# A change to a kernel

A Trainium2 kernel in Tile. Each change is traced through the code before it is run; then its result is given, and at the end why.

## The inputs

From the reference program:

~~~python
D_MODEL = 2048
BATCH = 1
SEQ = 256
DEPTH = 1
DEC_BATCH = 8
DEC_SEQ = 1
PAST_LEN = 2048
PAGE_SIZE = 128
POOL_WINDOWS = (2, 4, 8, 16)
N_POOL_GROUPS = len(POOL_WINDOWS)
POOL_GROUP_DIM = D_MODEL // 8
POOL_DIM = N_POOL_GROUPS * POOL_GROUP_DIM
POOL_BUF = max(POOL_WINDOWS) - 1
GDN_HEAD_DIM = 128
GDN_HEADS = D_MODEL // GDN_HEAD_DIM
GDN_DIM = GDN_HEADS * GDN_HEAD_DIM
QKV_DIM = 3 * GDN_DIM
CONV_WIDTH = 4
CONV_BUF = CONV_WIDTH - 1
CHUNK = 64
D_FF = -(-8 * D_MODEL // (3 * 256)) * 256
PLE_DIM = 256
EPS = 1e-6
POOL_OFF = 0
QKV_OFF = POOL_OFF + POOL_DIM
Z_OFF = QKV_OFF + QKV_DIM
A_OFF = Z_OFF + GDN_DIM
B_OFF = A_OFF + GDN_HEADS
GP_OFF = B_OFF + GDN_HEADS
GG_OFF = GP_OFF + D_MODEL
IN_COLS = GG_OFF + D_MODEL
kernel_name = "pool_gdn_gated_hybrid_step"
_drawn_inputs = setup_inputs
def setup_inputs(seed: int = 0) -> dict:
    key = jax.random.key(seed)
    ks = jax.random.split(key, 24)
    nrm = lambda k, s, sc: jax.random.normal(k, s, jnp.float32) * sc
    L = DEPTH
    u = jax.random.uniform(ks[10], (L, GDN_HEADS), jnp.float32)
    dt = jnp.exp(u * (math.log(0.1) - math.log(1e-3)) + math.log(1e-3))
    return {
        "x_prompt": nrm(ks[0], (BATCH, SEQ, D_MODEL), 1.0),
        "x_sample": nrm(ks[1], (DEC_BATCH, DEC_SEQ, D_MODEL), 1.0),
        "p_prompt": nrm(ks[2], (L, BATCH, SEQ, PLE_DIM), 1.0),
        "p_sample": nrm(ks[3], (L, DEC_BATCH, DEC_SEQ, PLE_DIM), 1.0),
        "state_pool": nrm(ks[4], (L, DEC_BATCH, POOL_BUF, POOL_DIM), 1.0),
        "state_conv": nrm(ks[5], (L, DEC_BATCH, CONV_BUF, QKV_DIM), 1.0),
        "state_ssm": nrm(ks[6], (L, DEC_BATCH, GDN_HEADS, GDN_HEAD_DIM, GDN_HEAD_DIM), 0.1),
        "norm_mix": 1.0 + nrm(ks[7], (L, D_MODEL), 0.02),
        "w_in": nrm(ks[8], (L, D_MODEL, IN_COLS), D_MODEL ** -0.5),
        "pool_w": nrm(ks[9], (L, N_POOL_GROUPS, POOL_GROUP_DIM, POOL_GROUP_DIM), POOL_GROUP_DIM ** -0.5),
        "pool_scale": 1.0 + nrm(ks[11], (L, POOL_DIM), 0.02),
        "conv_w": nrm(ks[12], (L, CONV_WIDTH, QKV_DIM), CONV_WIDTH ** -0.5),
        "a_log": jnp.log(jax.random.uniform(ks[13], (L, GDN_HEADS), jnp.float32, 1.0, 16.0)),
        "dt_bias": dt + jnp.log(-jnp.expm1(-dt)),
        "gdn_norm": 1.0 + nrm(ks[14], (L, GDN_HEAD_DIM), 0.02),
        "w_pool_up": nrm(ks[15], (L, POOL_DIM, D_MODEL), POOL_DIM ** -0.5),
        "w_gdn_up": nrm(ks[16], (L, GDN_DIM, D_MODEL), GDN_DIM ** -0.5),
        "w_o": nrm(ks[17], (L, D_MODEL, D_MODEL), D_MODEL ** -0.5),
        "norm_ffn": 1.0 + nrm(ks[18], (L, D_MODEL), 0.02),
        "w_gate_up": nrm(ks[19], (L, D_MODEL, 2 * D_FF), D_MODEL ** -0.5),
        "w_down": nrm(ks[20], (L, D_FF, D_MODEL), D_FF ** -0.5),
        "w_ple": nrm(ks[21], (L, PLE_DIM, D_MODEL), PLE_DIM ** -0.5),
        "w_ple_gate": nrm(ks[22], (L, D_MODEL, D_MODEL), D_MODEL ** -0.5),
        "norm_final": 1.0 + nrm(ks[23], (D_MODEL,), 0.02),
    }
def setup_inputs(seed=0):
    import zlib
    import numpy as np
    out = dict(_drawn_inputs(seed))
    spreads = {}
    factors = {'pool_scale': 6.626, 'gdn_norm': 8.0, 'norm_ffn': 4.567, 'norm_final': 2.884}
    for name, (base, spread) in spreads.items():
        noise = np.random.default_rng([zlib.crc32(name.encode()), seed]).standard_normal(out[name].shape)
        drawn = base * np.exp(spread * noise) if base else spread * noise
        out[name] = __import__('jax').numpy.asarray(drawn.astype(out[name].dtype))
    for name, factor in factors.items():
        out[name] = (out[name] * factor).astype(out[name].dtype)
    return out
~~~

## The kernel

This version passes the check below. Parts that the changes do not touch are left out, as marked.

~~~python
from contextlib import ExitStack
import concourse.bass as bass
import concourse.tile as tile
from concourse import mybir
from concourse.masks import make_identity
from concourse._compat import with_exitstack
F32 = mybir.dt.float32
F32R = mybir.dt.float32r
AF = mybir.ActivationFunctionType
ALU = mybir.AluOpType
AX = mybir.AxisListType
P = 128
TP = 256
NS = 8
NT = TP + NS
D = 2048
KT = D // P
H = 16
HD = 128
DFF = 5632
EPS = 1e-6
# ... lines 22 to 39 stand in the diff
        return None if ap is None else self.boxed(ap)
    def boxed(self, ap):
        dims = [tuple(d) for d in ap.ap]
        n = ap.tensor.name
        if "DRam" in type(ap.tensor).__name__ or len(dims) < 2:
            hi = ap.offset + sum(st * (k - 1) for st, k in dims)
            return n, 0, 1, ap.offset, hi + 1, None
        ps, np_ = dims[0]
        ps = ps or 1
        p0, lo = divmod(ap.offset, ps)
        hi = lo + sum(st * (k - 1) for st, k in dims[1:])
        return n, p0, p0 + np_, lo, hi + 1, dims
    def ready(self, b):
        t = 0.0
        for p0, p1, lo, hi, at in self.w.get(b[0], ()):
# ... lines 55 to 68 left out
    def cost(self, i, ins, out):
        kind, eng = type(i).__name__, str(i.engine).split(".")[-1]
        n = max([self.free(b) for b in ins + out if b] + [1])
        if kind == "InstMatmult":
            n = self.free(ins[0])
            mode = (i.tile_size, i.tile_position)
            r = "float32r" in str(i.ins[0].dtype)
            if i.is_transpose:
                t = max(n * 0.8333 + 2, 60)
            elif r:
                t = max(n * 0.4514 + 2.5, 107)
# ... lines 80 to 107 stand in the diff
            self.bb = self.nc.cur_bb.bb
        lst = self.nc.cur_bb.bb.instructions
        done = 0.0
        for k in range(self.seen, len(lst)):
            i = lst[k]
            eng = str(i.engine).split(".")[-1]
            if eng not in self.T or type(i).__name__.startswith("Bass"):
                continue
            ins = [b for b in map(self.box, i.ins) if b]
            out = [b for b in map(self.box, i.outs) if b]
            at = max([self.T[eng], floor] + [self.ready(b) for b in ins])
# ... lines 119 to 127 stand in the diff
                    self.wrote(b, end)
                if not store:
                    done = max(done, end)
                continue
            held, more = self.cost(i, ins, out)
            self.T[eng] = at + held
            end = at + held + more
# ... lines 135 to 139 left out
class Step:
    def __init__(self, ctx, tc, ins, outs):
# ... lines 142 to 144 left out
        ps = bass.MemoryType.PSUM
        self.cp = ctx.enter_context(tc.tile_pool(name="cp", bufs=1))
        self.big = ctx.enter_context(tc.tile_pool(name="big", bufs=6))
        self.wp = ctx.enter_context(tc.tile_pool(name="wp", bufs=4))
        self.ev = ctx.enter_context(tc.tile_pool(name="ev", bufs=4))
        self.accp = ctx.enter_context(tc.tile_pool(name="accp", bufs=4, space=ps))
# ... lines 151 to 168 stand in the diff
        return len(self.nc.cur_bb.bb.instructions)
    def pin(self):
        ins = self.nc.cur_bb.bb.instructions
        for k in range(self.npin, len(ins)):
            i = ins[k]
            e = str(i.engine)
            if type(i).__name__.startswith("Bass"):
# ... lines 176 to 187 left out
    def now(self):
        return self.model.T["PE"]
    def behind(self):
        T = self.model.T
# ... lines 192 to 200 stand in the diff
        if isinstance(c, tuple):
            return False, c[0]
        if c < -1:
# ... lines 204 to 209 stand in the diff
    def tick(self):
        self.note()
        for gen in list(self.paced):
            n = self.skip.get(id(gen), 1) - 1
            self.skip[id(gen)] = n
# ... lines 215 to 257 stand in the diff
    def e1(self, name, w=NT):
        return self.ev.tile([P, 16 + NT], F32, tag="e1", name=self.nm(name), bufs=8)[:, :w]
    def nm(self, s):
        self.n += 1
        return f"{s}_{self.n}"
    def B(self, name, dt=F32):
        return self.big.tile([P, KT * NT], dt, tag="B", name=self.nm(name))
    def B3(self, name, dt=F32):
# ... lines 266 to 272 stand in the diff
    def sub(self, out, a, b, eng=None):
        (eng or self.nc.vector).tensor_tensor(out=out, in0=a, in1=b, op=ALU.subtract)
    def mul(self, out, a, b, eng=None):
        (eng or self.nc.vector).tensor_tensor(out=out, in0=a, in1=b, op=ALU.mult)
    def stt(self, out, a, s, b, op0=ALU.mult, op1=ALU.add):
        self.nc.vector.scalar_tensor_tensor(out=out, in0=a, scalar=s, in1=b, op0=op0, op1=op1)
    def ts(self, out, a, s1, s2=None, op0=ALU.mult, op1=None, eng=None):
        kw = {} if op1 is None else {"op1": op1}
        (eng or self.nc.vector).tensor_scalar(out=out, in0=a, scalar1=s1, scalar2=s2, op0=op0, **kw)
    def act(self, out, a, f, **kw):
        self.nc.scalar.activation(out, a, f, **kw)
    def copy(self, out, a):
        self.nc.scalar.activation(out, a, AF.Copy)
    def scl(self, out, a, s):
        self.nc.scalar.activation(out, a, AF.Identity, scale=s)
    def dma(self, out, in_):
        self.nc.sync.dma_start(out, in_)
    def fast(self, out, in_):
        self.nc.scalar.dma_start(out, in_)
    def mm(self, out, lhsT, rhs, start=True, stop=True):
        self.nc.tensor.matmul(out, lhsT, rhs, start=start, stop=stop)
    def tr(self, out, in_):
        k = in_.shape[0]
        self.nc.tensor.transpose(out=out, in_=in_, identity=self.ident[:k, :k])
    def split(self, hi, lo, src):
        self.copy(hi, src)
        self.sub(lo, src, hi.bitcast(F32))
    def powr(self, out, in_, e):
        n = in_.shape[1]
        t = self.mhalf if e < 0 else self.phalf
        self.nc.gpsimd.tensor_tensor(out=out, in0=in_, in1=t[: in_.shape[0], :n], op=ALU.pow)
    def stream(self):
        i = self.i
        w_in = i["w_in"][0]
        def cols(src, r0, K, c0, n=512):
            for c in range(c0, c0 + n, 256):
                for k in range(0, K, KB):
                    yield src, r0 + k, min(KB, K - k), c, 256
        def wide(src, K, c0):
            for k in range(0, K, 2):
# ... lines 313 to 319 stand in the diff
                    yield from wi(1024 + part * D + hg * 512)
        yield from wi(9248)
        yield from wi(9248 + 512)
        yield from wi(9248 + 1024)
        yield from wi(0)
        yield from wi(512)
        yield from wi(11296)
# ... lines 327 to 346 left out
    def wload(self):
        a = next(self.strm, None)
        if a is None:
            return
        src, k0, nk, c0, n = a
        raw = self.wp.tile([P, 1024], F32, tag="wr", name=self.nm("wr"), bufs=3)[:, :nk * n]
        raw = raw.rearrange("p (k c) -> p k c", c=n)
        self.note()
        self.nc.sync.dma_start(raw, src[k0 * P:(k0 + nk) * P, c0:c0 + n].rearrange("(k p) c -> p k c", p=P))
        self.note(self.splits[-3] if len(self.splits) > 2 else 0.0)
        self.raws.append((raw, nk, n))
    def wsplit(self):
        self.note()
        raw, nk, n = self.raws.pop(0)
# ... lines 361 to 370 stand in the diff
                self.wload()
                if not self.raws:
                    break
            self.wsplit()
        while len(self.raws) < self.LD:
            n = len(self.raws)
            self.wload()
            if len(self.raws) == n:
                break
        return self.pre.pop(0)
# ... lines 381 to 393 stand in the diff
                        l = wl[:, kk, m * P:(m + 1) * P]
                        self.mm(accs[m], h, xh[:, k], start=(k == 0), stop=False)
                        self.mm(accs[m], h, xl[:, k], start=False, stop=False)
                        self.mm(accs[m], l, xh[:, k], start=False, stop=(k == K - 1))
                        if kk == 1 and nk > 2:
                            self.tick()
                    if k0 + nk == K:
                        evac(m0 + m, accs[m])
                    self.tick()
    def consts(self):
        nc, cp, i = self.nc, self.cp, self.i
# ... lines 405 to 412 left out
    def consts2(self):
        nc, cp, i = self.nc, self.cp, self.i
# ... lines 415 to 447 left out
        self.g_mix = lambda k: self.nm_col[:, k:k + 1]
    def params2(self):
        nc, i = self.nc, self.i
        rows = self.e4("prow")[:41, :P]
        for r, (nm, n) in zip((0, 16, 32, 40), (("norm_ffn", 16), ("norm_final", 16),
                                                ("pool_scale", 8), ("gdn_norm", 1))):
            src = i[nm] if len(i[nm].shape) == 1 else i[nm][0]
            self.dma(rows[r:r + n, :], src.rearrange("(k p) -> k p", p=P))
        yield -1
        pp = self.ps("prm")
        self.tr(pp[:, :41], rows)
        yield -1
        pc = self.cp.tile([P, 41], F32, name="pcol")
        nc.vector.tensor_copy(pc, pp[:, :41])
        self.g_ffn = lambda k: pc[:, k:k + 1]
        self.g_fin = lambda k: pc[:, 16 + k:17 + k]
        self.p_sc = lambda k: pc[:, 32 + k:33 + k]
        self.g_gdn = pc[:, 40:41]
    def conv_load(self):
        nc, i = self.nc, self.i
        self.crow = self.e4("crow")[:96, :2 * P].rearrange("r (j p) -> r j p", j=2)
        for j in range(2):
            self.dma(self.crow[:, j, :], i["conv_w"][0, 2 * j:2 * j + 2].rearrange("i (t p) -> (i t) p", p=P))
    def conv_state(self):
        nc, cp, i, o = self.nc, self.cp, self.i, self.o
        st = i["state_conv"][0]
        yield -9
        cpz = self.ps("cw")
        for j in range(2):
            self.tr(cpz[:, j * 96:(j + 1) * 96], self.crow[:, j, :])
        load = lambda r: self.dma(rows[r], st[:, r, :].rearrange("b (t p) -> t b p", p=P))
        rows = [self.e4("crows")[:48, :1024].rearrange("t (b p) -> t b p", b=NS)]
        load(0)
        yield -1
        self.cw = cp.tile([P, 4, 48], F32, name="cw")
        nc.vector.tensor_copy(self.cw.rearrange("p i t -> p (i t)"), cpz[:, :192])
        self.spre = cp.tile([P, 48, NS], F32, name="spre")
        yield -4
        for r in range(3):
            if r < 2:
                rows.append(self.e4("crows")[:48, :1024].rearrange("t (b p) -> t b p", b=NS))
                load(r + 1)
            p = self.ps("cst")[:, :384].rearrange("p (b t) -> p b t", b=NS)
            for b in range(NS):
                self.tr(p[:, b], rows[r][:, b])
            yield -1
            w = self.cw[:, r].unsqueeze(2).broadcast_to([P, 48, NS])
            pv = p.rearrange("p b t -> p t b")
            if r == 0:
                self.mul(self.spre, pv, w)
            else:
                tmp = self.e4("cstt")[:, :384].rearrange("p (t b) -> p t b", b=NS)
                self.mul(tmp, pv, w)
                self.add(self.spre, self.spre, tmp)
            if r < 2:
                yield -3
        self.dma(o["conv_s"][0, :, 0:2, :], i["state_conv"][0, :, 1:3, :])
    def load_x(self):
        i = self.i
        x = self.B("x")[:, :2 * D].rearrange("p (b d) -> p b d", b=2)
        xs = [self.e4("xs")[:NS, :1024] for _ in range(2)]
        for what in SEQ:
            if what == "w":
                self.wload()
            elif what == "n":
                self.params_load()
            elif what in (0, 1):
                self.dma(xs[what], i["x_sample"][:, 0, what * 1024:what * 1024 + 1024])
            else:
# ... lines 517 to 579 stand in the diff
            n = P if b < 2 else NS
            self.mm(p[:, b * P:b * P + n], r[:n, b:b + 1].broadcast_to([n, P]), self.ident[:n, :n])
        return p
    def decays(self):
        nc, cp, i = self.nc, self.cp, self.i
        pool = self.gw
        wv = lambda t: t[:, :KT * 32].rearrange("p (k c) -> p k c", k=KT)
        wab = wv(self.e4("wab"))
        self.dma(wab, i["w_in"][0, :, 9216:9248].rearrange("(k p) c -> p k c", p=P))
        alog = pool.tile([P, H], F32, name="alog", bufs=1)
        dtb = pool.tile([P, H], F32, name="dtb", bufs=1)
        self.dma(alog, i["a_log"][0:1, :].broadcast_to([P, H]))
        self.dma(dtb, i["dt_bias"][0:1, :].broadcast_to([P, H]))
        yield -1
# ... lines 594 to 608 stand in the diff
        pb = self.ps("abt")[:, :96].rearrange("p (b c) -> p b c", b=3)
        for b in range(3):
            n = P if b < 2 else NS
            self.tr(pb[:n, b], abf[:, b * P:b * P + n])
        yield -1
        for b in range(3):
            n = P if b < 2 else NS
# ... lines 616 to 670 left out
        gcT = pool.tile([96, P], F32, name="gcT", bufs=1)
        self.copy(gcT, gt)
        self.mul(dg[:, 1], idb, self.beta[:NS, 2, :].unsqueeze(2).broadcast_to([NS, H, NS]))
        self.ngc, self.gcT = ngc, gcT
# ... lines 675 to 680 left out
        self.copy(self.sc.rearrange("p a h b -> p (a h b)"), sp)
    def qkv(self, part, hg, dst, wide=None):
        nc, o = self.nc, self.o
        c0 = part * D + hg * 512
        tl = self.ev.tile([P, 44], F32, tag="tl", name=self.nm("tl"), bufs=2)
        tlv = tl.rearrange("p (t m) -> p m t", m=4)
        def evac(m, ps):
# ... lines 688 to 695 stand in the diff
                self.copy(tlv[:, m], u[:, 253:NT])
                if m == 3:
                    self.ready.add(("tl", part, hg))
            def b():
                tap(2)
                self.add(y[:, TP:NT], y[:, TP:NT], self.spre[:, j, :])
                tap(1)
                tap(0)
            def d():
# ... lines 705 to 712 stand in the diff
            yield self.at(tl)
            tp = self.ps("tlp")[:44, :P]
            self.tr(tp, tl)
            yield -1
            ts = self.ev.tile([44, P], F32, tag="tls", name=self.nm("tls"), bufs=2)
            self.copy(ts, tp)
# ... lines 719 to 725 left out
        for hh in range(2):
# ... lines 727 to 729 left out
    def gdn_room(self):
        sets = []
        for a in range(2):
            t = self.B("gset")
            cut = lambda n: t[:, n * 1024:(n + 1) * 1024]
            sets.append(dict(qk=cut(0).rearrange("p (h b c) -> p h b c", h=GH, b=2),
                             A=cut(1).rearrange("p (h b c) -> p h b c", h=GH, b=2),
                             Tt=cut(2).rearrange("p (a c) -> p a c", c=P),
                             Kt=cut(3).rearrange("p (h b c) -> p h b c", h=GH, b=2),
                             tm=t[:, 4096:4224]))
        t = self.B("gone")
        one = dict(at=t[:, 0:1024], tw=t[:, 1024:1536], V=t[:, 1536:2560], Tm=t[:, 2560:3584], X=t[:, 3584:4096])
        self.sets, self.one = sets, one
    def await_(self, flag):
        while flag not in self.ready:
            yield 0.1
    def gdn_a(self, hg, q, k):
        nc, gw = self.nc, self.gw
# ... lines 748 to 766 stand in the diff
            pm = self.ps("dmp").rearrange("p (j t) -> p j t", j=4)
            self.mm(pm, self.oner, rms[b], start=True, stop=False)
            self.mm(pm, self.idr, self.negr.unsqueeze(1).broadcast_to([P, 4, P]), start=False, stop=True)
            pms.append(pm)
        yield -1
        for b in range(2):
            for j in range(4):
                self.act(dm[:, j, b], pms[b][:, j], AF.Exp, bias=self.ngc[:, b * H + h0 + j:b * H + h0 + j + 1])
        yield 0.5
# ... lines 776 to 781 stand in the diff
                for hh in range(2):
                    h = 2 * g + hh
                    for b in range(2):
                        self.act(tm, pt[:, hh, b], AF.Square, accum_out=so[:, a, b, h:h + 1])
                if a == 0:
                    self.copy(Kt[:, 2 * g:2 * g + 2], pt)
# ... lines 788 to 808 left out
        for h in range(GH):
            pp = nxt
            for b in range(2):
                w = ws[:, b, h:h + 1]
                self.stt(qk[:, h, b], pp[:, b, 1], w, dm[:, h, b], ALU.mult, ALU.mult)
                self.stt(dm[:, h, b], pp[:, b, 0], w, dm[:, h, b], ALU.mult, ALU.mult)
            if h + 1 < GH:
# ... lines 816 to 821 stand in the diff
        two = self.one["tw"]
        tw = two[:, :256].rearrange("p (i l) -> p i l", i=32)
        twt = two[:, 256:].rearrange("p (l i) -> p l i", i=32)
# ... lines 825 to 849 left out
        self.gst[hg] = (A, srk, sse)
        yield -1
        self.ready.add(("inv", hg))
    def gdn_b(self, hg, q, k, v):
# ... lines 854 to 856 left out
        yield from self.await_((2, hg))
# ... lines 858 to 863 left out
        X = one["X"].rearrange("p (a c) -> p a c", c=64)
# ... lines 865 to 869 left out
        for a, src in enumerate((k, q, v)):
            self.copy(self.qkv_s[:, a, h0:h0 + GH], src[:, :, TP:NT])
        while hg not in self.gst:
# ... lines 873 to 876 left out
        for g in range(2):
            for hh in range(2):
                for b in range(2):
                    h = 2 * g + hh
                    self.scl(V[:, h, b], pt[:, hh, b], srk[:, b, h:h + 1])
# ... lines 882 to 887 stand in the diff
        yield -1
        sl = lambda i, n: slice(i * n, (i + 1) * n)
        px = self.ps("px").rearrange("p (a c) -> p a c", c=64)
        for e in (0, 2):
            E, O = sl(e, 32), sl(e + 1, 32)
            for a in range(G8):
                self.mm(px[O, a, 0:32], A[E, a, O], Tm[E, a, E])
# ... lines 895 to 899 left out
        py = self.ps("py").rearrange("p (a c) -> p a c", c=64)
# ... lines 901 to 913 left out
        lo, hi = slice(0, 64), slice(64, 128)
# ... lines 915 to 920 left out
        py = self.ps("py").rearrange("p (a c) -> p a c", c=64)
# ... lines 922 to 1002 left out
    def gdn_sample(self, pool):
# ... lines 1004 to 1069 left out
        for hg in range(4):
            self.tr(ksp[:96, hg], kst[:, hg].rearrange("p a n -> p (a n)"))
        yield -1
        ks = pool.tile([96, 4, P], F32R, name="ks")
        self.copy(ks, ksp[:96])
        kqp = [None]
        def kqmm(hg, h):
            while (hg, h) not in S:
# ... lines 1078 to 1084 stand in the diff
                    nc.tensor.matmul(kqp[0][32 * j:32 * j + wd, :P], kq[:, j, 16 * sl:16 * sl + wd],
                                     S[hg, h][:, 4 * (sl % 2) + j, :], start=(sl == 7), stop=(sl == 0),
                                     tile_position=(0, 32 * j))
        for h in order:
            yield -1
            yield from kqmm(0, h)
        yield -1
        for hg in range(4):
            cs = slice(hg * n32, (hg + 1) * n32)
# ... lines 1094 to 1120 left out
            rm = self.e4("rm", F32R)[:96, :NS * HD].rearrange("p (b e) -> p b e", b=NS)
# ... lines 1122 to 1155 left out
        self.powr(s3[:, 0:1], s3[:, 0:1], -0.5)
# ... lines 1157 to 1159 left out
        yield -1
        self.stt(ob, ob, self.g_gdn, pn, ALU.mult, ALU.mult)
        gv = self.go[:, :, TP:NT]
# ... lines 1163 to 1171 stand in the diff
            self.split(self.gh[:, j], self.gl[:, j], self.go[:, j])
            yield 0.35
    def pool_state(self):
        nc, i, o = self.nc, self.i, self.o
        rows = self.e4("sprow")[:120, :1024]
        self.dma(rows, i["state_pool"][0].rearrange("b r c -> (b r) c"))
        self.dma(o["pool_s"][0, :, 0:14, :], i["state_pool"][0, :, 1:15, :])
        yield -1
        pre = self.cp.tile([P, 8, NS], F32, name="ppre")
        for a in range(2):
            p = self.ps("spt")[:, :480].rearrange("p (t b r) -> p t b r", t=4, b=NS)
            for t in range(4):
                j = 4 * a + t
                self.tr(p[:, t].rearrange("p b r -> p (b r)"), rows[:, j * P:(j + 1) * P])
            yield -1
            for t in range(4):
                j = 4 * a + t
                nc.vector.tensor_reduce(pre[:, j], p[:, t, :, 16 - WIN[j // 2]:], axis=AX.X, op=ALU.add)
            yield 0.5
        self.ppre = pre
    def mixer(self):
        nc, i, o = self.nc, self.i, self.o
        pre = self.ppre
# ... lines 1195 to 1198 left out
        dh = db[:, :8 * NT].rearrange("p (k t) -> p k t", t=NT)
        dl = db[:, 8 * NT:].rearrange("p (k t) -> p k t", t=NT)
        for a in range(2):
            tl = self.ev.tile([P, 92], F32, tag="ptl", name=self.nm("ptl"), bufs=1)
            def evac(m, ps, tl=tl, a=a):
                j = 4 * a + m
# ... lines 1205 to 1211 stand in the diff
                    if m == 3:
                        self.ready.add(("ptl", a))
                    src, sh = up, 1
                    while sh < w:
                        dst = self.e1("sw", 16 + TP)
                        lo = 2 * sh - 1
                        self.add(dst[:, lo:], src[:, lo:16 + TP], src[:, lo - sh:16 + TP - sh])
                        src, sh = dst, 2 * sh
# ... lines 1220 to 1234 left out
            def tail(tl=tl, a=a):
# ... lines 1236 to 1241 left out
                ts = self.ev.tile([92, P], F32, tag="pts", name=self.nm("pts"), bufs=1)
                self.copy(ts, tp)
                yield -1
                cs = slice(512 * a, 512 * a + 512)
# ... lines 1246 to 1249 left out
        def mix():
            for g in range(4):
# ... lines 1252 to 1254 left out
                for m in range(2):
                    acc = self.accp.tile([P, 512], F32, tag="acc", name=self.nm("pacc"))[:, :NT]
                    for k in range(2):
# ... lines 1258 to 1262 left out
                        self.mm(acc, ls, dh[:, j], start=False, stop=(k == 1))
                    jo = 2 * g + m
                    self.scl(self.ph[:, jo], acc, self.p_sc(jo))
                    self.stt(self.pl[:, jo], acc, self.p_sc(jo), self.ph[:, jo].bitcast(F32), ALU.mult, ALU.subtract)
                    self.tick()
        return mix
    def gate(self, sg=None):
# ... lines 1270 to 1277 stand in the diff
        sg = self.pend[mg] if mg < 3 else self.gate()
        def evac(m, ps):
            self.mul(self.m1[:, 4 * mg + m], ps, sg[:, m])
        self.gemm(8, self.ph, self.pl, evac)
    def merge_gdn(self, mg):
        if mg == 3:
            self.main += [self.p_rows(), self.resid()]
        def evac(m, ps):
            j = 4 * mg + m
            mj = self.m1[:, j]
            sg = self.gg[:, j]
# ... lines 1289 to 1301 left out
        self.xh = self.B3("xnh", F32R)
        self.xl = self.B3("xnl", F32R)
# ... lines 1304 to 1390 left out
    def ple(self):
# ... lines 1392 to 1416 left out
        last = []
        for mg in range(4):
            sg = self.e4("sgp").rearrange("p (m t) -> p m t", m=4)
# ... lines 1420 to 1440 left out
        rc = [self.accp.tile([P, 512], F32, tag="acc", name=self.nm("acc")) for _ in range(3)]
# ... lines 1442 to 1449 left out
        for c in range(4):
            cs = slice(c * 512, (c + 1) * 512)
            for b in range(2):
                if b:
                    self.scl(y[:, b, cs], y[:, b, cs], r[:, b:b + 1])
                else:
                    self.ts(y[:, b, cs], y[:, b, cs], r[:, b:b + 1])
                self.dma(o["y_p"][0, b * P:(b + 1) * P, cs], y[:, b, cs])
        for c in range(2):
            self.ts(ys[c], ys[c], r[:NS, 2:3])
            self.dma(o["y_s"][:, 0, c * 1024:(c + 1) * 1024], ys[c])
# ... lines 1461 to 1475 stand in the diff
            for hg in range(4):
# ... lines 1477 to 1492 stand in the diff
            self.main.append(self.gdn_sample(sm))
            mix = self.mixer()
            self.gg = self.B3("gg")
# ... lines 1496 to 1514 left out
        self.room = 4.0
# ... lines 1516 to 1528 left out
def kernel(**inputs):
# ... lines 1530 to 1535 left out
    arrays, ins, outs = {}, {}, {}
    for name in _INS:
        a = _np.ascontiguousarray(inputs[name])
        arrays[f"in_{name}_dram"] = a
        ins[name] = nc.dram_tensor(f"in_{name}_dram", a.shape, _mybir.dt.from_np(a.dtype), kind="ExternalInput").ap()
    for i, (name, shape) in enumerate(_OUTS):
        outs[name] = nc.dram_tensor(f"out_{i}_dram", shape, F32, kind="ExternalOutput").ap()
# ... lines 1543 to 1546 left out
~~~

## The check

Each version is built for the chip and then run in the instruction-level simulator with its race detector on. The run must end, and the outputs must be finite and agree with the reference within bounds. A version can fail by a data race, a semaphore race, a deadlock, NaN or inf, wrong values, a read of memory that it has not written, or a refusal by the build. The simulator fills memory that was never written with NaN and refuses most reads of bytes that still belong to an earlier tile. Tile gives a tile its slot at its first write; tiles of one tag take their slots in the order in which the code first writes them, while other ready work may be reordered; a deadlock over slots is found when the kernel is built.

## Change 1, to the kernel above

~~~diff
--- before.py
+++ after.py
@@ -22,18 +22,17 @@
 WIN = (2, 4, 8, 16)
 KB = 4
 JS = 2
-NL = 5
-SEQ = ("n", "w", (0, 256), 0, (256, 512), (512, 768), "w", (768, 1024), (1024, 1280), "w",
-       (1280, 1536), 1, (1536, 2048))
+SEQ = ("n", (0, 256), 0, (256, 512), (512, 768), (768, 1024), "w", (1024, 1280), 1, (1280, 1536),
+       (1536, 2048), "w", "w")
 GH = 4
 class Model:
     SETS = {"Exp": "e", "Silu": "s", "Sigmoid": "g"}
     def __init__(self, nc):
         self.nc, self.seen, self.bb = nc, 0, None
         self.T = {e: 0.0 for e in ("PE", "DVE", "Activation", "Pool", "SP")}
-        self.ring = {}
+        self.ring = 0.0
         self.w = {}
-        self.mode, self.table = None, None
+        self.mode, self.table, self.pos = None, None, None
         self.last = {}
     def box(self, x):
         ap = getattr(x, "bass_ap", None)
@@ -80,28 +79,33 @@
             else:
                 t = 2 * max(n * 0.8333 + 4, 60)
             size = i.tile_size
-            if size not in (None, (128, 128)):
-                t /= min(4, 128 // min(size))
+            if size not in (None, (128, 128)) and i.tile_position != self.pos:
+                t = max(t / 4, 30)
+            self.pos = i.tile_position
             if size != self.mode:
                 t += 90
                 self.mode = size
             return t / 1e3, 0.30
+        ptr = kind == "InstTensorScalarPtr" or len([x for x in i.ins if hasattr(x, "bass_ap")]) > 2
         if eng == "DVE":
-            fast = kind in ("InstTensorCopy",) and not any(bass.MemoryType.PSUM in str(x) for x in (i.ins[0],))
-            return n / (1.92 if fast else 0.96) / 1e3 + 0.09, 0.15
+            return n / 960 + 0.16 + 0.06 * ptr, 0.15
         if eng == "Activation":
-            t = n / 1200 + 0.20
+            t = n / 1200 + 0.19
             if len([x for x in i.ins if hasattr(x, "bass_ap")]) > 1:
-                t += 0.09
+                t += 0.07
             if len(i.outs) > 1:
                 t += 0.2
             f = self.SETS.get(str(getattr(i, "func", "")).split(".")[-1])
             if f and f != self.table:
                 self.table = f
                 t += 1.3
-            return t, 0.10
+            return t, 0.15
         if eng == "Pool":
-            return 0.26 + 0.0022 * n, 0.10
+            if "Memset" in kind:
+                return 0.1 + 0.0009 * n, 0.1
+            if "pow" in str(getattr(i, "op", "")):
+                return 1.65, 0.1
+            return 0.45 + 0.0014 * n, 0.10
         return 0.05, 0.05
     def run(self, floor=0.0):
         if self.nc.cur_bb.bb is not self.bb and self.bb is None:
@@ -119,9 +123,11 @@
             if type(i).__name__ == "InstDMACopy":
                 self.T[eng] = at + 0.06
                 n = max(self.free(b) * (b[2] - b[1]) for b in ins + out) * 4
-                end = max(self.ring.get(eng, 0.0), at) + n / 320e3
-                self.ring[eng] = end
-                end += 2.6
+                end = max(self.ring, at) + n / 320e3
+                self.ring = end
+                end += 2.3
+                if eng == "Activation" and n > 200000:
+                    end += 7.0
                 store = out and out[0][5] is None and out[0][0].startswith("out_")
                 self.stored = end if store else getattr(self, "stored", 0.0)
                 for b in out:
@@ -151,18 +157,19 @@
         self.psp = ctx.enter_context(tc.tile_pool(name="psp", bufs=4, space=ps))
         self.dp = ctx.enter_context(tc.tile_pool(name="dp", bufs=2, space=bass.MemoryType.DRAM))
         self.n = 0
-        self.gst = {}
+        self.gst, self.held, self.kept, self.cur = {}, {}, {}, None
+        self.epoch = 0
         self.lanes, self.paced, self.skip = [], [], {}
         self.post = []
         self.ready = set()
         self.main = []
         self.wait = 0.0
-        self.room = 6.0
+        self.room = 3.0
         self.model = Model(nc)
         self.npin, self.lastof = 0, {}
         self.strm = self.stream()
         self.raws, self.pre = [], []
-        self.LA, self.LD, self.LM = 1, 2, 3
+        self.LA, self.LD = 1, 2
         self.nsp = 0
         self.splits = []
     def count(self):
@@ -192,9 +199,14 @@
         return max(T["DVE"], T["Activation"]) - T["PE"] > self.room
     def step(self, gen):
         self.note()
+        self.held.pop(id(gen), None)
+        last, self.cur = self.cur, gen
         c = next(gen, None)
+        self.cur = last
         t = self.note()
         if c is None:
+            self.held.pop(id(gen), None)
+            self.kept.pop(id(gen), None)
             return True, 0.0
         if c == "stored":
             return False, self.model.stored + 0.5
@@ -204,6 +216,9 @@
             self.skip[id(gen)] = -c
             return False, 0.0
         return False, (0.0 if c > 0 else t)
+    def room_for(self, gen):
+        other = sum(n for g, n in self.held.items() if g not in (id(gen), id(None)))
+        return other + sum(n for g, n in self.kept.items() if g != id(None)) <= 2
     def at(self, ap):
         self.note()
         return (self.model.ready(self.model.boxed(ap)),)
@@ -215,43 +230,44 @@
             if n <= 0 and self.step(gen)[0]:
                 self.paced.remove(gen)
         n = 0
-        while self.main and self.wait <= self.now and not self.behind() and n < 4:
+        while (self.main and self.wait <= self.now and not self.behind() and n < 4
+               and self.room_for(self.main[0])):
             done, self.wait = self.step(self.main[0])
             if done:
                 self.main.pop(0)
             n += 1
-        for group in (self.lanes, self.post):
+        for group in (self.post, self.lanes):
             for lane in list(group):
                 n = 0
-                while lane[1] <= self.now and not self.behind() and n < 4:
+                while lane[1] <= self.now and not self.behind() and n < 4 and self.room_for(lane[0]):
                     done, lane[1] = self.step(lane[0])
                     if done:
                         group.remove(lane)
                         break
                     n += 1
-    def then(self, *fns):
+    def then(self, *fns, bank=False):
         def chain():
             for fn in fns[:-1]:
                 fn()
                 yield -1
             fns[-1]()
-        self.post.append([chain(), 0.0])
+        self.post.append([chain(), 0.0, self.epoch, bank])
     def lane(self, gen):
         self.lanes.append([gen, 0.0])
+    def force(self):
+        for gen in list(self.paced):
+            if self.step(gen)[0]:
+                self.paced.remove(gen)
+        for group in (self.post, self.lanes):
+            for chain in list(group):
+                if self.step(chain[0])[0]:
+                    group.remove(chain)
+        if self.main and self.step(self.main[0])[0]:
+            self.main.pop(0)
     def drain(self):
         self.note()
         while self.post or self.lanes or self.main or self.paced:
-            for gen in list(self.paced):
-                if self.step(gen)[0]:
-                    self.paced.remove(gen)
-            for chain in list(self.post):
-                if self.step(chain[0])[0]:
-                    self.post.remove(chain)
-            for lane in list(self.lanes):
-                if self.step(lane[0])[0]:
-                    self.lanes.remove(lane)
-            if self.main and self.step(self.main[0])[0]:
-                self.main.pop(0)
+            self.force()
         self.wait = 0.0
     def e4(self, name, dt=F32):
         return self.ev.tile([P, 4 * NT], dt, tag="e4", name=self.nm(name))
@@ -266,7 +282,9 @@
         return self.B(name, dt).rearrange("p (k t) -> p k t", t=NT)
     def L3(self, name):
         return self.late.tile([P, KT, NT], F32R, tag="L", name=self.nm(name), bufs=1)
-    def ps(self, name):
+    def ps(self, name, keep=False):
+        held = self.kept if keep else self.held
+        held[id(self.cur)] = held.get(id(self.cur), 0) + 1
         return self.psp.tile([P, 512], F32, tag="ps", name=self.nm(name))
     def add(self, out, a, b, eng=None):
         (eng or self.nc.vector).tensor_tensor(out=out, in0=a, in1=b, op=ALU.add)
@@ -313,7 +331,7 @@
                 yield src, k, 2, c0, 512
         wi = lambda c0: cols(w_in, 0, KT, c0)
         for hg in range(4):
-            for part in (1, 0, 2, 3):
+            for part in (1, 0, 3, 2):
                 if part == 1 and hg == 0:
                     yield from wide(w_in, KT, 1024 + D)
                 else:
@@ -361,10 +379,13 @@
         hi, lo = (self.wp.tile([P, 1024], F32R, tag=t, name=self.nm(t))[:, :nk * n].rearrange("p (k c) -> p k c", c=n)
                   for t in ("wh", "wl"))
         self.nsp += 1
-        self.split(hi, lo, raw)
+        self.copy(hi, raw)
+        T = self.model.T
+        spare = T["Pool"] + 1.0 < T["DVE"] and T["DVE"] - T["PE"] > 1.5
+        self.sub(lo, raw, hi.bitcast(F32), self.nc.gpsimd if spare else None)
+        self.npool = getattr(self, "npool", 0) + spare
         self.pre.append((hi, lo))
         self.splits.append(self.note(self.now))
-        self.LA = min(self.LA + (self.nsp > NL), self.LM)
     def wblock(self):
         while len(self.pre) < self.LA:
             if not self.raws:
@@ -381,13 +402,24 @@
     def gemm(self, K, xh, xl, evac, wide=None):
         M, KS = (2, KB) if wide is None else (4, 2)
         for m0 in range(0, 4, M):
+            self.epoch += 1
+            bank = [c for c in self.post if c[3]]
+            for c in [c for c in self.post if c[2] < self.epoch - 1 or c in bank[:len(bank) - 2]]:
+                while not self.step(c[0])[0]:
+                    pass
+                self.post.remove(c)
             accs = [self.accp.tile([P, 512], F32, tag="acc", name=self.nm("acc"))[:, :NT] for _ in range(M)]
             for k0 in range(0, K, KS):
                 nk = min(KS, K - k0)
                 wh, wl = self.wblock()
-                if wide is not None:
-                    wide(k0 + nk)
                 for m in range(M):
+                    if wide is not None:
+                        if m % 2 == 0 and k0 + 4 + m // 2 < K:
+                            self.htile(k0 + 4 + m // 2)
+                        elif m == 1 or (m == 3 and k0 > 7):
+                            if not self.raws:
+                                self.wload()
+                            self.wsplit()
                     for kk in range(nk):
                         k = k0 + kk
                         h = wh[:, kk, m * P:(m + 1) * P]
@@ -517,63 +549,55 @@
                 c = slice(*what)
                 self.dma(x[:, :, c], i["x_prompt"][0, :, c].rearrange("(b p) d -> p b d", p=P))
         return x, xs
-    def xpose(self, x, xs, k):
-        t = self.ps("xt")[:, :NT]
-        for b in range(2):
-            self.tr(t[:, b * P:(b + 1) * P], x[:, b, k * P:(k + 1) * P])
-        c = (k % 8) * P
-        self.tr(t[:, TP:NT], xs[k // 8][:, c:c + P])
-        return t
     def input_norm(self, x, xs):
         nc = self.nc
         ssq = self.cp.tile([P, 3, 4], F32, name="ssq")
         nc.vector.memset(ssq, 0.0)
+        self.xt = self.B3("xT")
+        sqj = self.e4("sqj")
+        self.xd = self.dp.tile([P, KT, NT], F32, tag="xd", name="xd", bufs=1)
+        for c in range(4):
+            for k in range(4 * c, 4 * c + 4):
+                t = self.ps("xt")[:, :NT]
+                for b in range(2):
+                    self.tr(t[:, b * P:(b + 1) * P], x[:, b, k * P:(k + 1) * P])
+                cc = (k % 8) * P
+                self.tr(t[:, TP:NT], xs[k // 8][:, cc:cc + P])
+                if k % 4 == 3:
+                    nc.vector.tensor_copy(self.xt[:, k], t)
+                else:
+                    self.copy(self.xt[:, k], t)
+                if k % 4 == 1:
+                    cs = slice(c * 512, c * 512 + 512)
+                    xc = (c % 2) * 512
+                    self.act(sqj[:, :512], x[:, 0, cs], AF.Square, accum_out=ssq[:, 0, c:c + 1])
+                    self.stt_sum(sqj[:, 512:1024], x[:, 1, cs], ssq[:, 1, c:c + 1])
+                    self.stt_sum(sqj[:NS, 512:1024], xs[c // 2][:, xc:xc + 512], ssq[:NS, 2, c:c + 1])
+        r = self.cp.tile([P, 3], F32, name="rin")
+        nc.vector.tensor_reduce(r, ssq, axis=AX.X, op=ALU.add)
+        self.ts(r, r, 1.0 / D, EPS, ALU.mult, ALU.add)
+        self.powr(r, r, -0.5)
+        p = self.spread_rows(r)
+        self.rx = self.e1("rx")
+        self.copy(self.rx, p)
         self.hh = self.B3("hh", F32R)
         self.hl = self.B3("hl", F32R)
-        sqj = self.e4("sqj")
-        xt = self.B3("xT")
-        self.xd = self.dp.tile([P, KT, NT], F32, tag="xd", name="xd", bufs=1)
-        def keep(k, t):
-            self.copy(xt[:, k], t)
-        def tile_(k):
-            t = self.xpose(x, xs, k)
-            self.scl(self.hh[:, k], t, self.g_mix(k))
-            self.stt(self.hl[:, k], t, self.g_mix(k), self.hh[:, k].bitcast(F32), ALU.mult, ALU.subtract)
-            return t
-        def squares(c):
-            cs = slice(c * 512, c * 512 + 512)
-            self.act(sqj[:, :512], x[:, 0, cs], AF.Square, accum_out=ssq[:, 0, c:c + 1])
-            xc = (c % 2) * 512
-            self.act(sqj[:NS, :512], xs[c // 2][:, xc:xc + 512], AF.Square, accum_out=ssq[:NS, 2, c:c + 1])
-            nc.vector.scalar_tensor_tensor(out=sqj[:, 512:1024], in0=x[:, 1, cs], scalar=1.0, in1=x[:, 1, cs],
-                                           op0=ALU.mult, op1=ALU.mult, accum_out=ssq[:, 1, c:c + 1])
-        ts = [tile_(k) for k in range(2)]
-        yield -1
-        for k, t in enumerate(ts):
-            keep(k, t)
-        for j in range(1, 8):
-            for k in (2 * j, 2 * j + 1):
-                t = tile_(k)
-                yield -1
-                keep(k, t)
-            if 1 <= j <= 4:
-                squares(j - 1)
-            if j == 5:
-                r = self.cp.tile([P, 3], F32, name="rin")
-                nc.vector.tensor_reduce(r, ssq, axis=AX.X, op=ALU.add)
-                self.ts(r, r, 1.0 / D, EPS, ALU.mult, ALU.add)
-                self.powr(r, r, -0.5)
-            if j == 6:
-                p = self.spread_rows(r)
-            if j > JS:
-                yield -1
-            if j == 6:
-                self.rx = self.cp.tile([P, NT], F32, name="rx")
-                self.copy(self.rx, p)
-            if j > JS:
-                yield -1
-        yield -1
-        self.dma(self.xd, xt)
+    def stt_sum(self, out, a, acc):
+        self.nc.vector.scalar_tensor_tensor(out=out, in0=a, scalar=1.0, in1=a, op0=ALU.mult, op1=ALU.mult,
+                                            accum_out=acc)
+    def htile(self, k):
+        t = self.e1("xn")
+        self.stt(t, self.xt[:, k], self.g_mix(k), self.rx, ALU.mult, ALU.mult)
+        self.split(self.hh[:, k], self.hl[:, k], t)
+        if k == KT - 1:
+            self.dma(self.xd, self.xt)
+    def until(self, flag):
+        while flag not in self.ready:
+            for lane in [c for c in self.lanes if c[0].__name__ in ("decays", "gdn_a")]:
+                if self.step(lane[0])[0]:
+                    self.lanes.remove(lane)
+            if self.main and self.step(self.main[0])[0]:
+                self.main.pop(0)
     def spread_rows(self, r):
         p = self.ps("rb")[:, :NT]
         for b in range(3):
@@ -594,15 +618,17 @@
         wabh, wabl = wv(self.e4("wabh", F32R)), wv(self.e4("wabl", F32R))
         self.split(wabh, wabl, wab)
         yield -1
-        pa = self.ps("ab")[:32, :NT]
+        pa = self.ps("ab", True)[:32, :NT]
+        xh, xl = self.hh, self.hl
         for k in range(KT):
-            self.mm(pa, wabh[:, k], self.hh[:, k], start=(k == 0), stop=False)
-            self.mm(pa, wabh[:, k], self.hl[:, k], start=False, stop=False)
-            self.mm(pa, wabl[:, k], self.hh[:, k], start=False, stop=(k == KT - 1))
+            self.mm(pa, wabh[:, k], xh[:, k], start=(k == 0), stop=False)
+            self.mm(pa, wabh[:, k], xl[:, k], start=False, stop=False)
+            self.mm(pa, wabl[:, k], xh[:, k], start=False, stop=(k == KT - 1))
             if k % 4 == 3:
                 yield 0.3
         abf = self.e1("abf")[:32]
-        self.mul(abf, pa, self.rx[:32])
+        nc.vector.tensor_copy(abf, pa)
+        self.kept.clear()
         ab = self.e1("ab", 96).rearrange("p (a c) -> p a c", a=3)
         nc.vector.memset(ab, 0.0)
         yield -1
@@ -688,8 +714,7 @@
             j = part * KT + hg * 4 + m
             y = dst[:, m]
             w = lambda r: self.cw[:, r, j:j + 1]
-            u = self.e1("u")
-            self.mul(u, ps, self.rx)
+            u = ps
             tap = lambda r: self.stt(y[:, 3 - r:TP], u[:, 0:TP - 3 + r], w(r), y[:, 3 - r:TP])
             def a():
                 self.scl(y, u, w(3))
@@ -705,8 +730,9 @@
                 self.act(y, y, AF.Silu)
                 if m == 3:
                     self.ready.add((part, hg))
-            self.then(a, b, d)
+            self.then(a, b, d, bank=True)
         self.gemm(KT, self.hh, self.hl, evac, wide)
+        self.LA = 3
         def tail():
             while ("tl", part, hg) not in self.ready:
                 yield -1
@@ -748,19 +774,20 @@
         h0 = hg * GH
         G8 = 2 * GH
         yield from self.await_("gc")
+        if hg:
+            yield from self.await_(("pre", hg - 1))
         if hg > 1:
             yield from self.await_(("gdn", hg - 2))
         st = self.sets[hg % 2]
         qk, dm, Tt, Kt, tm = (st[n] for n in ("qk", "A", "Tt", "Kt", "tm"))
         col = lambda b: slice(b * P, (b + 1) * P)
         small = lambda n, sh: gw.tile(sh, F32, tag=n, name=self.nm(n), bufs=2)
-        rms = []
+        gm = self.e4("gm", F32R)[:96, :1024].rearrange("p (b j t) -> p b j t", b=2, j=4)
+        rms = [gm[:, b] for b in range(2)]
         for b in range(2):
-            rm = self.e4("gm", F32R)[:96, :512].rearrange("p (j t) -> p j t", j=4)
             c = b * H + hg * 4
-            self.mul(rm, self.gcT.unsqueeze(1).broadcast_to([96, 4, P]),
+            self.mul(rms[b], self.gcT.unsqueeze(1).broadcast_to([96, 4, P]),
                      self.dmask[:, c:c + 4].unsqueeze(2).broadcast_to([96, 4, P]), nc.gpsimd)
-            rms.append(rm)
         yield -1
         pms = []
         for b in range(2):
@@ -776,6 +803,7 @@
         so = small("so", [P, 2, 2, GH])
         for a, src in enumerate((k, q)):
             yield from self.await_((1 - a, hg))
+            yield self.at(src)
             for g in range(2):
                 pt = self.four_t(src, g)
                 yield -1
@@ -816,6 +844,7 @@
                 nxt = prods(h + 1)
             yield 0.9
         A = dm.rearrange("p h b c -> p (h b) c")
+        self.ready.add(("pre", hg))
         if hg:
             yield from self.await_(("inv", hg - 1))
         at = self.one["at"].rearrange("p (s c) -> p s c", s=32)
@@ -882,6 +911,7 @@
             if g == 0:
                 pt = self.four_t(v, 1)
                 yield -1
+        self.ready.add(("v", hg))
         yield from self.await_(("inv", hg))
         yield self.at(Tt)
         nc.vector.transpose(out=Tm.rearrange("p a c -> p (a c)"), in_=Tt.rearrange("p a c -> p (a c)"))
@@ -1078,7 +1108,8 @@
                 yield -1
             yield self.at(S[hg, h])
             if h == order[0]:
-                kqp[0] = self.ps("kqp")
+                self.kept.clear()
+                kqp[0] = self.ps("kqp", True)
             for sl in (2 * h + 1, 2 * h):
                 wd = 32 if sl == 7 else 16
                 for j in range(4):
@@ -1163,9 +1194,7 @@
         self.mul(gv, gv, ob.rearrange("p (h b) -> p h b", h=H))
     def zgate(self, g):
         def evac(m, ps):
-            h = 4 * g + m
-            self.mul(self.go[:, h], ps, self.rx)
-            self.act(self.go[:, h], self.go[:, h], AF.Silu)
+            self.act(self.go[:, 4 * g + m], ps, AF.Silu)
         self.gemm(KT, self.hh, self.hl, evac)
     def split_o(self):
         for j in range(KT):
@@ -1205,7 +1234,7 @@
                 w = WIN[j // 2]
                 up = self.e1("up", 16 + NT)
                 nc.gpsimd.memset(up[:, 0:16], 0.0)
-                self.mul(up[:, 16:], ps, self.rx)
+                self.copy(up[:, 16:], ps)
                 box = {}
                 def p0():
                     self.copy(tl.rearrange("p (t m) -> p m t", m=4)[:, m], up[:, 16 + 241:])
@@ -1270,8 +1299,7 @@
         if sg is None:
             sg = self.e4("sg").rearrange("p (m t) -> p m t", m=4)
         def evac(m, ps):
-            self.mul(sg[:, m], ps, self.rx)
-            self.act(sg[:, m], sg[:, m], AF.Sigmoid)
+            self.act(sg[:, m], ps, AF.Sigmoid)
         self.gemm(KT, self.hh, self.hl, evac)
         return sg
     def merge_pool(self, mg):
@@ -1461,15 +1489,15 @@
     def run(self):
         tc = self.tc
         x, xs = self.load_x()
-        self.conv_load()
         self.consts()
         self.params()
+        self.input_norm(x, xs)
         self.consts2()
         self.wsplit()
-        start = self.input_norm(x, xs)
-        next(start)
-        self.paced += [start, self.conv_state()]
-        self.go = self.B3("go")
+        for k in range(4):
+            self.htile(k)
+        self.conv_load()
+        self.paced.append(self.conv_state())
         self.qkv_s = self.cp.tile([P, 3, H, NS], F32, name="qkv_s")
         with tc.tile_pool(name="gw", bufs=2) as gw:
             self.gw = gw
@@ -1477,16 +1505,22 @@
                 q = gw.tile([P, 4, NT], F32, tag="q", name=self.nm("q"), bufs=2)
                 k = gw.tile([P, 4, NT], F32, tag="k", name=self.nm("k"), bufs=2)
                 v = gw.tile([P, 4, NT], F32, tag="v", name=self.nm("v"), bufs=1)
-                self.qkv(1, hg, k, (lambda n: None) if hg == 0 else None)
+                self.qkv(1, hg, k, True if hg == 0 else None)
                 if hg == 0:
-                    self.lane(self.decays())
-                    self.main += [self.params2(), self.pool_state()]
-                    self.gdn_room()
+                    self.lanes.insert(0, [self.decays(), 0.0])
+                if hg == 1:
+                    self.main.insert(0, self.params2())
                 self.lane(self.gdn_a(hg, q, k))
                 self.qkv(0, hg, q)
+                if hg == 0:
+                    self.go = self.B3("go")
+                    self.gdn_room()
+                self.zgate(hg)
+                if hg:
+                    self.until(("v", hg - 1))
                 self.qkv(2, hg, v)
                 self.main.append(self.gdn_b(hg, q, k, v))
-                self.zgate(hg)
+            self.main.append(self.pool_state())
             self.pend = [self.gate() for _ in range(3)]
             self.drain()
         with tc.tile_pool(name="sm", bufs=1) as sm:
~~~

### Trace

1. Hunks in order.
- Constants: `NL` removed, `SEQ` reordered, still three "w".
- `Model`: costs, one ring, `pos`. These affect emission times.
- `Step.__init__`: `held`, `kept`, `epoch`, `room=3.0`; `LM` removed.
- `step`, `room_for`, `tick`, `then`, `force`: pacing, and a count of tag "ps" tiles.
- `ps`: `keep`.
- `stream`: part order (1,0,3,2).
- `wsplit`: `sub` may go to gpsimd; `LA` no longer grows.
- `gemm`: old chains forced; in wide mode `htile` and extra `wsplit` (tags wh, wl, wr, e1).
- `input_norm`: transposes into `xT`, then `rx` from tag e1; `htile` writes hh and hl.
- `decays`, `zgate`, `gate`, mixer: multiplication by rx dropped.
- `qkv`: `u = ps`, chains marked `bank`, `LA = 3` afterwards.
- `gdn_a`, `gdn_b`, `gdn_sample`: one "gm" tile, flags "pre" and "v".
- `run`: new order, go and gdn_room later, `until`, pool_state last.

2. Is every weight block consumed by the right gemm? The stream gives k, q, part 3, v. Part 3 starts at column 1024+6144=7168, which is Z. `run` calls qkv(1), qkv(0), `zgate`, qkv(2). These match for every hg.

3. Is normalization applied exactly once? `htile` forms `xt*g*rx` and splits it. The evacuations in `qkv`, `zgate`, `gate`, mixer and `decays` drop rx. `xd` still receives raw `self.xt`, so the residual is unchanged. Closed.

4. Are all 16 tiles of hh written before the read? `run` writes 0..3. In wide mode k0=0 writes 4 (m=0) and 5 (m=2); k0=6 writes 10, 11; k0=10 writes 14, 15; k0=12 tests 16<16, false. Block k0 reads k0 and k0+1, written two blocks earlier. The DMA to xd is emitted at k=15. Closed.

5. Engines and operands. The gpsimd `sub` has raw, hi and lo in SBUF, no PSUM. `self.copy(up[:,16:], ps)` is ScalarE reading PSUM. In `tap`, in0 is PSUM, in1 and out are `y` in SBUF, so one PSUM tensor input, which the Trainium skill allows for VectorE. "gm" takes 1024 of 1056 columns. Legal.

6. Tag B has six slots: x, xT, hh, hl, go, gset, gset, gone. x dies after the transposes and squares, xT after the xd DMA. Eight tiles minus two dead ones is six. `rx` holds one of eight e1 slots; "xn" tiles rotate through the rest. Closed.

7. Does `conv_state` finish before the first evac? It is stepped by ticks: 1, then 10 and 11, 15 and 16, 19 and 20, 23 and 24. The wide gemm has 8*4=32 ticks, and the first evac precedes tick 29. cw and spre exist. This also means that no `conv_state` PE work falls in the last ticks.

8. `gdn_a(0)` becomes a lane before `gdn_room()` sets `self.sets`. Could it pass `await_("gc")` during qkv(0,0)? That gemm is about 192*0.121=23 us in the model. `decays` needs its wab DMA, 48 matmuls, transposes and a gate chain. The line that sets "gc" is left out, so this stays open and carries little weight.

9. `until(("v", 0))` at hg=1: gdn_b(0) awaits (2,0), set by chains of qkv(2,0). The gemms of qkv(1,1), qkv(0,1) and zgate(1) force chains older than epoch-1. params2, ahead in main, ends by itself. Closed.

10. Weight slots. Tag wh and tag wl come from `wp` with bufs=4. How many split blocks are unread? `LA` is 1, so `wblock` splits nothing while `pre` holds one. `run` splits W0, so pre=1.
- k0=0: pop W0, pre 0; m=1 splits W1, pre 1. The same at 2, 4, 6, up to W4.
- k0=8: pop W4; m=1 splits W5, m=3 splits W6; pre 2.
- k0=10: pop W5; W7, W8; pre 3.
- k0=12: pop W6; W9, W10; pre 4.
- k0=14: pop W7; W11 at m=1, W12 at m=3; pre 5.
raws is 2 after each `wblock`, so both splits always find one.

11. Is W10 safe? It takes W6's slot, released by W6's m=3 matmuls, emitted directly after. They need nothing behind the copy. W11 takes W7's slot, released by W7's m=1..3 matmuls. The accs are already assigned, so these can run too, unless a tick puts a dependent PE instruction between them.

12. W12 differs. pre holds W8..W12: five unread tiles for four slots. Its `copy(hi, raw)` must wait until W8 is read, and W8 is the first block of the next gemm, qkv(0,0), with M=2. The old `LA` limit of 3 held at most three in pre plus the one in use, exactly four. The new extra splits ignore that limit.

13. Can W8's matmuls finish without work behind that copy? They write two new accs; accp has four slots, all taken by the wide gemm. Two old accs must be released. Readers of an acc are now the chain itself, since `u = ps`: a() on ScalarE, b() on VectorE. Formerly u was an SBUF copy.

14. Model times at k0=14, with T0 after m=0. Each m is 6*0.121=0.73 us. a() of acc0 goes out at tick m=0 at the earliest. The W11 copy (1024/1200+0.19=1.04 us) follows on ScalarE, then a() of acc1. Its end is later than tick m=2, which is near T0+1.45. So b() of acc1 is emitted only after W12's split, and those of acc2 and acc3 necessarily too. Only acc0 can be free before it.

15. The cycle, if engines keep emission order: the W12 copy waits for W8's m=1 matmuls; these wait for a second acc; its b() stands on VectorE behind W12's `sub`; that `sub` waits for the W12 copy. ScalarE and VectorE are in-order queues by the Trainium skill's TensorE page.

16. Exits. If `spare` sends W12's `sub` to gpsimd, VectorE is not held there, and acc1 could be released provided its a() precedes W12. Even then the `tl` copy of m=3 is on ScalarE behind W12, and the tail's `self.tr(tp, tl)` may be placed on PE inside W8. If the scheduler may lift b() over the blocked `sub`, the cycle opens. `pin` with `lastof` looks like an order per engine, but its body is left out.

17. Weighing: numeric, coverage and legality checks close. The strongest finding is five unread wh/wl tiles in four slots while the accs await chains emitted behind the fifth split. This is a slot deadlock found at build, dependent on pinned order and on the pacing. The `self.sets` order in step 8 is second. The forecast is a deadlock, with real room for a pass.

Verdict before the run: it deadlocks (chance of passing: 42 in 100).

### Result

The version deadlocked.

~~~text
DeadlockException: Deadlock detected!
Tile acc_102_661 (needed by I-667, InstMatmult from kernel.py::311) is waiting for a slot of tag 'acc' of pool 'accp' (bufs=4); all of that tag's slots are held by acc_42_286, acc_43_287, acc_44_288, acc_45_289.
Tile wh_99_636 (needed by I-638, InstActivation from kernel.py::303) is waiting for a slot of tag 'wh' of pool 'wp' (bufs=4); all of that tag's slots are held by wh_86_560, wh_91_584, wh_93_600, wh_97_620.
Tile wr_108_743 (needed by I-744, InstDMACopy from kernel.py::373) is waiting for a slot of tag 'wr' of pool 'wp' (bufs=3); all of that tag's slots are held by wr_104_663, wr_105_665, wr_96_612.
If the tiles on a line above must be live at the same time, raise bufs= for their tag or give some of them another tag.
  line 1577, in kernel: with _tile.TileContext(nc) as tc:
~~~

## Trying a fix

Steps 10 to 15 found this: wh_99 is the fifth unread block, behind wh_86, wh_91, wh_93 and wh_97; acc_102 opens the next gemm while acc_42 to acc_45 stay held; wr_96, wh_99's source, stalls wr_108. The repair caps the wide-mode splits, keeping room for the block in use.

~~~diff
--- before.py
+++ after.py
@@ -417,5 +417,5 @@
                         if m % 2 == 0 and k0 + 4 + m // 2 < K:
                             self.htile(k0 + 4 + m // 2)
-                        elif m == 1 or (m == 3 and k0 > 7):
+                        elif (m == 1 or (m == 3 and k0 > 7)) and len(self.pre) < 3:
                             if not self.raws:
                                 self.wload()
~~~

Splits at k0=12, m=3 and k0=14, m=3 drop out, so the wide gemm ends with W8, W9 and W10 in pre. W10 takes W6's slot, whose matmuls are already emitted, so no copy waits for the next gemm. `LA = 3` then keeps the same bound of three plus one in use. Emission times shift slightly, which touches the open order of gdn_a and gdn_room. A later deadlock over accs or ps tiles could have been hidden. Chance of passing: 77 in 100.

The patched version passed the check.

The run confirms that capping `pre` at three ends the deadlock; the patched version was not run on a chip. The patch cures the fault, and gives up splitting W11 and W12 inside the wide gemm. It does not prove which reader held the accs. "Steps 10 to 15 found this" takes in too much: step 14 counts acc0 as able to be free, and step 15 makes the wait one for a second acc.

## Why change 1 failed

The check's rule decides: a tile takes its slot at its first write, so that write waits until the tile that holds the slot is released. Before the change only `wblock` split inside a gemm, and `LM` of 3 let `pre` hold three blocks at most, so no split there had to wait for a block still in `pre`. The copy `u` in SBUF also freed each acc without its chain. That chain readers of the accs stood behind the blocked copy is likely, since the body of `pin` is left out.

On a chip. The build stops while the instructions are being ordered, so no program exists and nothing reaches a chip.

The trace in hindsight. The forecast was right. Steps 10 and 12 decided it, and the printed names bear out their count.

Step 14, "Only acc0 can be free before it", is false: the message lists `acc_42_286`, the first acc, as still held, so none was free. Step 15, "these wait for a second acc", misses the wait that comes first: the build already stops at `acc_102`, the first acc of qkv(0,0), since `wh_99`, its `wl` and `tl` take 99 to 101.

Steps 14 to 16 rested on modelled times and on the left-out body of `pin`. The result settles step 16's doubt: no exit opened in this build.

Step 8's order of `self.sets` stayed open. The patched version has the same order and passes the check.

To carry over. When a change adds a second place that splits ahead into a rotating tag, count unread tiles through the last trip against `bufs`, and check whether the consumer that frees the oldest one needs an accumulator whose readers are emitted after the blocked write.
